# A change to a kernel

A Trainium2 kernel in raw Bass. Each change is traced through the code before it is run; then its result is given, and at the end why.

## The inputs

From the reference program:

~~~python
D_MODEL = 2048
BATCH = 1
SEQ = 256
DEPTH = 1
MIX_WIDTH = D_MODEL
GDN_WIDTH = MIX_WIDTH // 2
GDN_HEAD_DIM = 128
GDN_HEADS = GDN_WIDTH // GDN_HEAD_DIM
GDN_CHUNK = 64
CONV_WIDTH = 4
RG_WIDTH = MIX_WIDTH - GDN_WIDTH
RG_BLOCKS = 8
RG_BLOCK_DIM = RG_WIDTH // RG_BLOCKS
LRU_C = 8.0
N_GROUPS = 4
EXPERTS_PER_GROUP = 8
N_EXPERTS = N_GROUPS * EXPERTS_PER_GROUP
TOP_K = 2
EXPERT_FF = D_MODEL // 4
NORM_EPS = 1e-6
IN_COLS = 4 * GDN_WIDTH + 2 * GDN_HEADS + 2 * RG_WIDTH
kernel_name = "hymba_gdn_rglru_hmoe_block"
~~~

The reference program's inputs, by name, type and shape:

~~~text
x: float32 [1, 256, 2048]
norm_mix_w: float32 [1, 2048]
w_in: float32 [1, 2048, 6160]
gdn_conv_w: float32 [1, 4, 3072]
gdn_a_log: float32 [1, 8]
gdn_dt_bias: float32 [1, 8]
gdn_norm_w: float32 [1, 128]
rg_conv_w: float32 [1, 4, 1024]
rg_conv_b: float32 [1, 1024]
rg_w_rgate: float32 [1, 8, 128, 128]
rg_b_rgate: float32 [1, 1024]
rg_w_igate: float32 [1, 8, 128, 128]
rg_b_igate: float32 [1, 1024]
rg_lambda: float32 [1, 1024]
rg_norm_w: float32 [1, 1024]
w_out: float32 [1, 2048, 2048]
norm_ffn_w: float32 [1, 2048]
router_w_group: float32 [1, 2048, 4]
router_b_group: float32 [1, 4]
router_w_expert: float32 [1, 2048, 32]
router_b_expert: float32 [1, 32]
expert_w1: float32 [1, 32, 2048, 512]
expert_w3: float32 [1, 32, 2048, 512]
expert_w2: float32 [1, 32, 512, 2048]
norm_final_w: float32 [2048]
~~~

## The kernel

This version passes the check below. Parts that the changes do not touch are left out, as marked.

~~~python
from contextlib import ExitStack
import numpy as np
# ... lines 3 to 8 stand in the diff
ACT = mybir.ActivationFunctionType
AX = mybir.AxisListType
P = 128
D = 2048
T = 256
NT = T // P
KD = D // P
NH = 8
HD = 128
CH = 64
NC = T // CH
TAPS = 4
GW = NH * HD
NG = 4
EG = 8
NE = NG * EG
# ... lines 25 to 30 stand in the diff
GELU_C = 0.044715
GELU_S = 0.7978845608028654
HD2 = D // 2
NP = NE // 2
# ... lines 35 to 38 left out
C_TRI = C_LV + LEVELS * P
# ... lines 40 to 42 left out
C_SEL = C_GRP + NE
# ... lines 44 to 74 left out
        self.eng, self.sem, self.base, self.n = eng, sem, 0, 0
# ... lines 76 to 90 left out
def build(nc, ins, out, slots=SLOTS):
    (x, norm_mix_w, w_in, gdn_conv_w, gdn_a_log, gdn_dt_bias, gdn_norm_w, rg_conv_w, rg_conv_b, rg_w_rgate,
     rg_b_rgate, rg_w_igate, rg_b_igate, rg_lambda, rg_norm_w, w_out, norm_ffn_w, router_w_group,
     router_b_group, router_w_expert, router_b_expert, expert_w1, expert_w3, expert_w2, norm_final_w, const) = ins
    with ExitStack() as ctx:
        def sb(name, shape, dt=F32):
            return ctx.enter_context(nc.sbuf_tensor(name, shape, dt))
# ... lines 98 to 103 stand in the diff
        mixT = sb("mixT", [P, KD, T])
        cst = sb("cst", [P, C_END])
        ye = sb("ye", [P, 2, 1024])
        misc = sb("misc", [P, 2688])
        class Region:
            def __init__(self, ap, size):
                self.ap, self.size, self.at = ap, size, 0
            def take(self, *dims):
                n = int(np.prod(dims))
                a = self.ap[:, self.at:self.at + n]
                self.at += n
                assert self.at <= self.size, (self.at, self.size)
                if len(dims) == 1:
# ... lines 117 to 124 stand in the diff
        th = R1.take(3, T)
        nat = R1.take(2, NT, HD)
        rhs = R1.take(2, NT, HD)
# ... lines 128 to 142 stand in the diff
        xc = R2.take(T)
        gg = R2.take(T)
# ... lines 145 to 150 left out
        S = R3.take(HD)
        rgw = R3.take(2, P)
        prm = sb("prm", [P, NQ, NH])
# ... lines 154 to 156 left out
        mixw = sb("mixw", [P, KD])
        ss4 = sb("ss4", [P, 4])
        sd4 = sb("sd4", [P, 4])
        r4 = sb("r4", [P, 4])
        eps_c = sb("eps_c", [P, 2])
# ... lines 162 to 169 stand in the diff
        bar = R0.take(12, T)
        tkn = R0.take(4, NT, 16)
# ... lines 172 to 180 stand in the diff
        wffn = ye[:, :, :].rearrange("p a b -> p (a b)")
        rw = fw[:, 6144:6144 + KD * 36].rearrange("p (k n) -> p k n", k=KD)
        rb = fw[:, 6720:6756]
        R4 = Region(fw[:, 6756:8192], 1436)
        lg = R4.take(NT, 8)
        le = R4.take(NT, NE)
        lm = R4.take(NT, NE)
        oh = R4.take(2, NT, NE)
# ... lines 189 to 192 left out
        slot = R4.take(NT, NE + 2)
        gate = R4.take(NT, NE)
# ... lines 195 to 197 left out
        R5 = Region(mixT[:, :, :].rearrange("p a b -> p (a b)"), 4096)
        y_pair = ye[:, :, :]
        hs = R5.take(FF)
# ... lines 201 to 205 left out
        R6 = Region(hT[:, :, :].rearrange("p a b -> p (a b)"), 4096)
        xT = R6.take(KD, P)
        junk2 = R6.take(D)
        ident = cst[:, C_ID:C_ID + P]
        ones = cst[:, C_ONE:C_ONE + P]
        s_cst = sem("s_cst")
# ... lines 212 to 218 stand in the diff
        s_xss = sem("s_xss")
        s_xh = sem("s_xh")
        s_xT = sem("s_xT")
        s_hT = sem("s_hT")
        s_hTa = sem("s_hTa")
# ... lines 224 to 231 left out
        s_prm = sem("s_prm")
        s_proj = sem("s_proj")
# ... lines 234 to 236 left out
        s_evac = sem("s_evac")
# ... lines 238 to 277 left out
        s_rt = sem("s_rt")
        s_mix = sem("s_mix")
# ... lines 280 to 287 stand in the diff
        s_rw = sem("s_rw")
        s_hss = sem("s_hss")
# ... lines 290 to 323 left out
        w_in_v = w_in[0].rearrange("(k p) n -> p k n", p=P)
        BLOCK_COL = [0, GW, 2 * GW, 3 * GW, 4 * GW + 2 * NH, 5 * GW + 2 * NH]
        x_v = x[0].rearrange("(t p) d -> p t d", p=P)
        w_out_v = w_out[0].rearrange("(k p) n -> p k n", p=P)
# ... lines 328 to 330 left out
        def _(sp):
            sp.dma_start(xn, x_v).then_inc(s_x, 16)
            sp.dma_start(cst[:, :], const).then_inc(s_cst, 16)
            rv = [(vec[0:96, 0, :], gdn_conv_w[0].rearrange("j (b h p) -> (j b h) p", p=P, h=NH)),
# ... lines 335 to 343 left out
                sp.dma_start(to, of).then_inc(s_vec, 16)
            sp.dma_start(wba, w_in_v[:, :, 4 * GW:4 * GW + 2 * NH]).then_inc(s_wba, 16)
# ... lines 346 to 397 stand in the diff
                with sp.Fori(1, NE) as e:
                    for piece in range(6):
                        sp.wait_ge(s_ed, (r * NE + e - 1) * 6 + piece + 1)
                        load_expert(e, piece)
                with sp.If(r + 1 < rounds):
                    for piece in range(6):
                        sp.wait_ge(s_ed, (r * NE + NE - 1) * 6 + piece + 1)
                        load_expert(0, piece)
                sp.nop()
            for t in range(NT):
                sp.wait_ge(s_fin, t + 1)
                sp.dma_start(out_v[:, t], x2[:, t]).then_inc(s_out, 16)
            sp.wait_ge(s_out, 16 * NT)
        @block.tensor
        def _(pe):
            def mm(o, l, r, start, stop):
                return nc.tensor.matmul(o, l, r, start=start, stop=stop, skip_group_check=True)
# ... lines 415 to 420 left out
            for k2 in range(KD // 2):
                if k2 == 0:
                    pe.wait_ge(s_xh, NT)
                if k2 >= 4:
                    pe.wait_ge(s_hT if k2 % 2 == 0 else s_hTa, (k2 - 4) // 2 + 1)
                for k in range(2):
                    for t in range(NT):
                        l = tr(bank[k2 % 4][:, (k * NT + t) * P:(k * NT + t + 1) * P],
                               xn[:, t, (2 * k2 + k) * P:(2 * k2 + k + 1) * P])
                l.then_inc(s_xT, 1)
            pe.wait_ge(s_hT, 4)
            pe.wait_ge(s_hTa, 4)
            pe.wait_ge(s_wba, 16)
# ... lines 434 to 447 stand in the diff
            def heads(h, fill):
                pe.wait_ge(s_rgw, h * 32 + 32)
                pe.wait_ge(s_rx, h + 1)
                mm(bank[5][:, 0:T], rgw[:, 0, :], xc, True, True)
                mm(bank[5][:, T:], rgw[:, 1, :], xc, True, True).then_inc(s_rgmm, 1)
# ... lines 453 to 460 left out
                mm(bank[6][:, :], cst[0:16, C_ONE:C_ONE + P], rsel[:, :, :].rearrange("p a b -> p (a b)"), True, True)\
# ... lines 462 to 475 left out
                pe.wait_ge(s_atm, h * LEVELS + 1)
# ... lines 477 to 480 left out
                for lv in range(1, LEVELS):
                    pe.wait_ge(s_atm, h * LEVELS + lv + 1)
                    pe.wait_ge(s_T, h * LEVELS + lv)
# ... lines 484 to 487 left out
                    pe.wait_ge(s_Pc, h * (LEVELS - 1) + lv)
# ... lines 489 to 493 left out
                pe.wait_ge(s_T, h * LEVELS + LEVELS)
# ... lines 495 to 500 left out
                for c in range(NC):
                    t, lo = c // 2, c % 2 * CH
                    hi = lo + CH
                    l = mm(bank[5][lo:hi, 0:P], tt[lo:hi, t, 1, lo:hi], rhs[lo:hi, 0, t, :], True, c == 0)
                    if c:
                        pe.wait_ge(s_nw, h + 1)
                        pe.wait_ge(s_S, h * 3 + c)
                        l = mm(bank[5][lo:hi, 0:P], nwT[:, c * CH:(c + 1) * CH], S, False, True)
# ... lines 509 to 511 left out
                    if c < NC - 1:
                        mm(bank[4][:, 0:HD], kdec[lo:hi, t, :], vn[lo:hi, t, :], True, True)
                    if c:
                        pe.wait_ge(s_qg, h + 1)
                        mm(bank[7][:, c * CH:(c + 1) * CH], S, qg[:, c * CH:(c + 1) * CH], True, False)
                    mm(bank[7][:, c * CH:(c + 1) * CH], vn[lo:hi, t, :], aa[lo:hi, t, 0, lo:hi], c == 0, True)\
                        .then_inc(s_o, 1)
                    fill(3)
# ... lines 520 to 525 stand in the diff
            for q in range(4):
                for t in range(NT):
# ... lines 528 to 530 left out
            with pe.Fori(1, NH) as i:
                steps = project(i)
                def fill(n):
                    for _ in range(n):
                        next(steps, None)
# ... lines 536 to 566 stand in the diff
                    pe.wait_ge(s_hn, NT)
                    pe.wait_ge(s_x2, 4)
                if k2 >= 4:
                    pe.wait_ge(s_h2T if k2 % 2 == 0 else s_h2Ta, (k2 - 4) // 2 + 1)
                for k in range(2):
                    for t in range(NT):
# ... lines 573 to 579 stand in the diff
                for k in range(KD):
                    l = mm(bank[4][:, t * 64:t * 64 + NG + NE], hT[:, k, t * P:(t + 1) * P], rw[:, k, :],
                           k == 0, k == KD - 1)
            l.then_inc(s_lgt, 1)
            pe.wait_ge(s_oh, 1)
            for t in range(NT):
                for u in range(t + 1):
                    for q in range(2):
                        mm(bank[5][:, t * NE:(t + 1) * NE], cst[:, C_TRI:C_TRI + P] if u == t else ones,
                           oh[:, q, u, :], u == 0 and q == 0, u == t and q == 1)
            for u in range(NT):
                for q in range(2):
                    l = mm(bank[5][:, 2 * NE:3 * NE], ones, oh[:, q, u, :], u == 0 and q == 0, u == 1 and q == 1)
# ... lines 593 to 605 left out
            def combine(m):
# ... lines 607 to 609 left out
                for i in range(8):
# ... lines 611 to 613 left out
                    mm(bank[6 + i % 2][:, :], placeT[:, col // 2, t * P:(t + 1) * P],
                       y_pair[:, col // 2, col % 2 * 512:col % 2 * 512 + 512], True, True).then_inc(s_comb, 1)
            def pair(n, r, p, first):
# ... lines 617 to 619 left out
                for j in range(2):
                    e = pe.snap(n * 2 + j)
                    for half in range(2):
                        for which in range(2):
                            pe.wait_ge(s_ew[half * 2 + which], e * 16 + 16)
                        for k in range(KD // 2):
# ... lines 626 to 632 stand in the diff
                    pe.wait_ge(s_hs, e + 1)
                    for k in range(FC):
                        l = tr(bank[3][:, k * P:(k + 1) * P], hs[:, k * P:(k + 1) * P])
                    l.then_inc(s_HT, 1)
                    if j == 0 and not first:
# ... lines 638 to 646 left out
                        pe.wait_ge(s_yeD, n * 2 + 1)
                    pe.wait_ge(s_g, e + 1)
# ... lines 649 to 655 stand in the diff
                                l = mm(bank[4 + i][side * 64:side * 64 + 64, :], gT[:, k, :],
                                       w2[:, k % 2, col:col + 512], k == 0, k == FC - 1)
                        if k % 2:
                            l.then_inc(s_ed, 1)
            with pe.Fori(0, rounds) as r:
                pair(pe.snap(r * NP), r, 0, True)
                with pe.Fori(1, NP) as p:
# ... lines 663 to 665 left out
        def _(act):
# ... lines 667 to 669 left out
            for t in range(NT):
                link(act.activation(junk, xn[:, t], ACT.Square, accum_out=stat[:, t:t + 1]))
            act.activation(stat[:, 2:4], stat[:, 0:2], ACT.Sqrt, scale=1.0 / D, bias=eps_c[:, 0:1]).then_inc(s_xss, 1)
            act.wait_ge(s_par, 1)
            for k2 in range(1, KD // 2, 2):
                act.wait_ge(s_xT, k2 + 1)
                for k in range(2):
# ... lines 677 to 682 stand in the diff
            act.activation(lamt[:, 1], lamt[:, 0], ACT.Exp, scale=-1.0).then_inc(s_lex, 1)
            act.wait_ge(s_ba, 1)
# ... lines 685 to 690 left out
            def evac(h, b):
                act.wait_ge(s_proj, h * 6 + b + 1)
                src = bank[b % 2][:, 0:T]
# ... lines 694 to 703 stand in the diff
                act.wait_ge(s_sel, h + 1)
                act.activation(lru[:, 0], bank[5][:, 0:T], ACT.Tanh, scale=0.5, bias=ph_bias(0)).then_inc(s_ri, 1)
# ... lines 706 to 728 left out
                for lv in range(1, LEVELS):
                    act.wait_ge(s_P, h * LEVELS + lv + 1)
                    act.activation(pm, bank[3][:, T:].rearrange("p (t i) -> p t i", t=NT), ACT.Copy).then_inc(s_Pc, 1)
                    if lv == 2:
                        tanh_next(0)
                        evac_next(1)
                    if lv == 4:
                        tanh_next(1)
                evac_next(2)
                act.wait_ge(s_w, h + 1)
                act.activation(nwT, bank[6][:, 0:T], ACT.Copy, scale=-1.0).then_inc(s_nw, 1)
                for c in range(NC):
                    lo = c % 2 * CH
                    act.wait_ge(s_v, h * NC + c + 1)
                    act.activation(vn[lo:lo + CH, c // 2, :], bank[5][lo:lo + CH, 0:P], ACT.Copy).then_inc(s_vn, 1)
# ... lines 744 to 749 stand in the diff
                act.activation(sq[:, 0], bank[7][:, 0:T], ACT.Square).then_inc(s_sq, 1)
                act.wait_ge(s_nss, h + 1)
                act.activation(rr, bank[4][:, :].rearrange("p (a b) -> p a b", a=2), ACT.Sqrt,
                               scale=1.0 / HD, bias=eps_c[:, 0:1]).then_inc(s_rt, 1)
                evac_next(4)
                evac_next(5)
# ... lines 756 to 761 left out
            PER = 4
            with act.Fori(1, NH) as i:
# ... lines 764 to 770 stand in the diff
            act.activation(stat[:, 2:4], stat[:, 0:2], ACT.Sqrt, scale=1.0 / D, bias=eps_c[:, 0:1]).then_inc(s_hss, 1)
            for k2 in range(1, KD // 2, 2):
                act.wait_ge(s_h2mm, k2 + 1)
                act.activation(hT[:, 2 * k2:2 * k2 + 2, :], bank[k2 % 4][:, :].rearrange("p (k i) -> p k i", k=2),
                               ACT.Copy).then_inc(s_h2Ta, 1)
            act.wait_ge(s_gex, 1)
            for t in range(NT):
                act.activation(le[:, t, 0:NG], lg[:, t, 0:NG], ACT.Exp, bias=gts[:, t, 0:1],
# ... lines 779 to 783 left out
            with act.Fori(0, rounds) as r:
                with act.Fori(0, NP) as p:
                    n = act.snap(r * NP + p)
                    for q in (1, 3):
                        act.wait_ge(s_xg, n * 4 + q + 1)
                        act.activation(xT[:, q * 4:q * 4 + 4, :], bank[1][:, :].rearrange("p (k i) -> p k i", k=4),
                                       ACT.Copy).then_inc(s_xeA, 1)
                    for j in range(2):
                        e = act.snap(n * 2 + j)
                        act.wait_ge(s_ed, e * 6 + 4)
                        act.activation(hs, bank[2][:, :], ACT.Copy).then_inc(s_hs, 1)
# ... lines 795 to 812 left out
        def _(dve):
# ... lines 814 to 834 left out
            V.tensor_copy(prm[:, 0:Q_BR, :], bank[7][:, 0:Q_BR * NH].rearrange("p (q h) -> p q h", h=NH))
            V.tensor_scalar(prm[:, Q_BR:Q_LAM, :], bank[7][:, Q_BR * NH:Q_LAM * NH].rearrange("p (q h) -> p q h", h=NH),
# ... lines 837 to 841 left out
            for t in range(NT):
                V.tensor_scalar(xn[:, t], xn[:, t], stat[:, 4 + t:5 + t], None, ALU.mult).then_inc(s_xh, 1)
            for k2 in range(0, KD // 2, 2):
                dve.wait_ge(s_xT, k2 + 1)
                for k in range(2):
# ... lines 847 to 852 stand in the diff
            V.tensor_scalar(prm[:, Q_LAM, :], lamt[:, 4], -0.5 * 8.0, None, ALU.mult)
            B = [bar[0:16, i] for i in range(12)]
            dve.wait_ge(s_bath, 1)
            dve.wait_ge(s_alog, 32)
            link(V.tensor_scalar(B[9], B[0], 0.5, 0.5, ALU.mult, ALU.add))
            link(V.tensor_scalar(B[1], bank[4][0:16, 0:T], par16[0:16, 1:2], None, ALU.add))
# ... lines 859 to 864 left out
            link(V.tensor_tensor(B[5], B[4], B[6], ALU.add))
            link(V.tensor_scalar(B[6], B[5], par16[0:16, 3:4], None, ALU.mult))
            link(V.tensor_tensor_scan(B[8], cmask[0:16, :], B[6], 0.0, ALU.mult, ALU.add))
            link(V.tensor_copy(rows[:, 0], B[8]))
            b8 = B[8].rearrange("p (c i) -> p c i", c=NC)
            V.tensor_tensor(B[7].rearrange("p (c i) -> p c i", c=NC), b8[:, :, CH - 1:CH].broadcast_to([16, NC, CH]),
                            b8, ALU.subtract).then_inc(s_barow, 1)
            def conv_taps(h, o, src, q, step):
# ... lines 873 to 886 left out
                i.then_inc(step, 1)
            def params(h):
                link(V.tensor_copy(pc[:, 0:Q_BR], prm[:, 0:Q_BR, h]))
            def conv(h, b):
                dve.wait_ge(s_evac, h * 6 + b + 1)
                conv_taps(h, cq[:, b], th[:, b], b, s_conv)
            def silu(h, b):
                dve.wait_ge(s_th, h * 3 + b + 1)
                V.scalar_tensor_tensor(cq[:, b], th[:, b], 1.0, cq[:, b], ALU.add, ALU.mult).then_inc(s_silu, 1)
            def conv_rx(h):
                dve.wait_ge(s_evac, h * 6 + 5)
                conv_taps(h, xc, xr, "rx", s_rx)
            def silu_z(h):
                V.scalar_tensor_tensor(sz, thz, 1.0, zr, ALU.add, ALU.mult)
            def select(h):
                link(V.tensor_copy(ph[:, :], prm[:, :, h]))
# ... lines 903 to 909 stand in the diff
                for t in range(NT):
                    V.tensor_scalar(gexp[:, t], bank[6][:, t * P:(t + 1) * P], ph[:, Q_GC + t:Q_GC + t + 1], 0.0,
                                    ALU.subtract, ALU.min)
                V.tensor_tensor(bm, bank[6][:, T:].rearrange("p (t i) -> p t i", t=NT),
                                cst[:, C_MS:C_MS + P].rearrange("p (a i) -> p a i", a=1).broadcast_to([P, NT, P]),
                                ALU.mult).then_inc(s_diff, 1)
                dve.wait_ge(s_ri, h * 2 + 2)
                V.tensor_scalar(lru[:, 2], lru[:, 0], 1.0, ph[:, Q_LAM:Q_LAM + 1], ALU.add, ALU.mult).then_inc(s_la, 1)
                dve.wait_ge(s_ss, h + 1)
                link(V.reciprocal(r4[:, :], sd4[:, :]))
                V.tensor_tensor(nat.rearrange("p b t i -> p (b t) i"), bank[2][:, :].rearrange("p (q i) -> p q i", q=4),
                                r4[:, :].rearrange("p (q a) -> p q a", a=1).broadcast_to([P, 4, P]), ALU.mult)\
                    .then_inc(s_nat, 1)
                V.tensor_tensor(rhs[:, 0], bank[3][:, 0:T].rearrange("p (t i) -> p t i", t=NT),
                                ph[:, Q_VB:Q_VB + NT].rearrange("p (q a) -> p q a", a=1).broadcast_to([P, NT, P]),
# ... lines 925 to 928 left out
                V.scalar_tensor_tensor(lru[:, 5], lru[:, 4], 1.0, lru[:, 5], ALU.add, ALU.mult).then_inc(s_m2, 1)
# ... lines 930 to 935 left out
                V.tensor_tensor(aa.rearrange("p t b i -> p (t b i)"), bank[5][:, :],
                                dec.rearrange("p t b i -> p (t b i)"), ALU.mult).then_inc(s_aa, 1)
                pre(0)
                idb = ident.rearrange("p (a i) -> p a i", a=1).broadcast_to([P, NT, P])
                dve.wait_ge(s_atm, h * LEVELS + 1)
                link(V.tensor_tensor(tt[:, :, 1, :], idb, atm[:, 0], ALU.subtract))
                dve.wait_ge(s_P, h * LEVELS + 1)
                V.tensor_tensor(tt[:, :, 0, :], idb, bank[3][:, T:].rearrange("p (t i) -> p t i", t=NT),
                                ALU.subtract).then_inc(s_T, 1)
                link(V.scalar_tensor_tensor(lru[:, 1], lru[:, 1], 1.0, xc, ALU.add, ALU.mult))
                dve.wait_ge(s_mu, h + 1)
# ... lines 947 to 952 stand in the diff
                                    bank[2][:, :], ALU.subtract).then_inc(s_T, 1)
                    if lv == 2:
# ... lines 955 to 960 stand in the diff
                        V.tensor_copy(S, bank[4][:, 0:HD]).then_inc(s_S, 1)
                    else:
                        V.scalar_tensor_tensor(S, S, egb[:, c * CH + CH - 1:c * CH + CH], bank[4][:, 0:HD],
                                               ALU.mult, ALU.add).then_inc(s_S, 1)
                    if c == 0:
# ... lines 966 to 971 stand in the diff
                link(V.reciprocal(rr.rearrange("p a b -> p (a b)"), rr.rearrange("p a b -> p (a b)")))
                V.tensor_tensor(mixT[:, h, :], qg, rr[:, 0], ALU.mult).then_inc(s_mix, 1)
                V.scalar_tensor_tensor(mixT[:, h + NH, :], lru[:, 1], ph[:, Q_RGN:Q_RGN + 1], rr[:, 1],
                                       ALU.mult, ALU.mult).then_inc(s_mix, 1)
# ... lines 976 to 983 stand in the diff
            V.tensor_copy(prm[:, Q_GC:Q_GC + NT, :], tkn[:, 0, :, NH:])
            V.tensor_scalar(prm[:, Q_VB:Q_VB + NT, :], tkn[:, 1, :, 0:NH], 0.5, None, ALU.mult)
            V.tensor_copy(prm[:, Q_KDEC:Q_KDEC + NT, :], tkn[:, 3, :, NH:])
            V.tensor_tensor(prm[:, Q_KB:Q_KB + NT, :], tkn[:, 1, :, 0:NH], tkn[:, 2, :, NH:], ALU.mult)\
                .then_inc(s_prm, 1)
            dve.wait_ge(s_prm, 1)
            select(0)
            with dve.Fori(1, NH) as i:
                link.enter(i - 1, PER_DVE)
                def pre(n):
# ... lines 994 to 996 left out
                    elif n == 1:
                        silu(i, 0)
                        conv(i, 1)
                    elif n == 2:
                        silu(i, 1)
                    elif n == 3:
# ... lines 1003 to 1021 stand in the diff
            link(V.reciprocal(stat[:, 4:6], stat[:, 2:4]))
            for t in range(NT):
                V.scalar_tensor_tensor(hn[:, t], x2[:, t], stat[:, 4 + t:5 + t], wffn, ALU.mult, ALU.mult)\
                    .then_inc(s_hn, 1)
            for k2 in range(0, KD // 2, 2):
                dve.wait_ge(s_h2mm, k2 + 1)
                V.tensor_copy(hT[:, 2 * k2:2 * k2 + 2, :], bank[k2 % 4][:, :].rearrange("p (k i) -> p k i", k=2))\
# ... lines 1029 to 1031 left out
            rbb = rb.rearrange("p (a i) -> p a i", a=1).broadcast_to([P, NT, NG + NE])
            link(V.tensor_tensor(lg[:, :, 0:NG], lgp[:, :, 0:NG], rbb[:, :, 0:NG], ALU.add))
            link(V.tensor_tensor(le, lgp[:, :, NG:NG + NE], rbb[:, :, NG:], ALU.add))
# ... lines 1035 to 1084 left out
            def adds(m):
                for i in range(8):
# ... lines 1087 to 1089 left out
                    V.tensor_tensor(x2c, x2c, bank[6 + i % 2][:, :], ALU.add).then_inc(s_add[t], 1)
            def pair(n, p, first):
# ... lines 1092 to 1096 left out
                for j in range(2):
                    e = dve.snap(n * 2 + j)
                    dve.wait_ge(s_eth, e + 1)
                    V.scalar_tensor_tensor(eth, eth, 1.0, b3[:, :, 0:SLOTS], ALU.add, ALU.mult).then_inc(s_u, 1)
# ... lines 1101 to 1123 left out
            with dve.Fori(0, rounds) as r:
# ... lines 1125 to 1127 left out
                with dve.Fori(1, NP) as p:
                    pair(dve.snap(r * NP + p), p, False)
# ... lines 1130 to 1135 stand in the diff
                V.scalar_tensor_tensor(x2[:, t], x2[:, t], stat[:, 4 + t:5 + t], wfin, ALU.mult, ALU.mult)\
                    .then_inc(s_fin, 1)
        @block.gpsimd
        def _(pool):
            G = nc.gpsimd
            def heads(h):
                pool.wait_ge(s_exp, h * 2 + 2)
                mq = cst[:, C_MQ:C_MQ + P].rearrange("p (a i) -> p a i", a=1).broadcast_to([P, NT, P])
                G.tensor_tensor(dec[:, :, 0, :], gexp, mq, ALU.mult).then_inc(s_dec, 1)
                G.tensor_tensor(dec[:, :, 1, :], gexp, bm, ALU.mult).then_inc(s_dec, 1)
                pool.wait_ge(s_nat, h + 1)
                for o, q in ((rhs[:, 1], Q_KB), (kdec, Q_KDEC)):
                    G.tensor_tensor(o, nat[:, 1], ph[:, q:q + NT].rearrange("p (q a) -> p q a", a=1)
                                    .broadcast_to([P, NT, P]), ALU.mult).then_inc(s_kb, 1)
                pool.wait_ge(s_aa, h + 1)
# ... lines 1151 to 1159 stand in the diff
        "expert_w2", "norm_final_w"]
def kernel(**inputs):
    import numpy as _np
    import concourse.bacc as _bacc
    from concourse import mybir as _mybir
    from concourse.bass_utils import run_bass_kernel_spmd as _run
# ... lines 1166 to 1177 left out
~~~

## The check

Each version is built for the chip and then run in the instruction-level simulator with its race detector on. The run must end, and the outputs must be finite and agree with the reference within bounds. A version can fail by a data race, a semaphore race, a deadlock, NaN or inf, wrong values, a read of memory that it has not written, or a refusal by the build. The simulator fills memory that was never written with NaN and refuses most reads of bytes that still belong to an earlier tile.

## Change 1, to the kernel above

~~~diff
--- before.py
+++ after.py
@@ -3,6 +3,7 @@
 import concourse.bass as bass
 from concourse import mybir
 F32 = mybir.dt.float32
+F32R = mybir.dt.float32r
 I32 = mybir.dt.int32
 U32 = mybir.dt.uint32
 ALU = mybir.AluOpType
@@ -25,6 +26,11 @@
 FF = 512
 FC = FF // P
 SLOTS = 64
+PIECE = 2048
+RING = 3
+SPLIT = 1280
+WOUT = [(n, c) for n in range(4) for c in (0, 2)] + [(n, c) for n in range(4) for c in (1, 3)]
+EW_AT = [5, 2, 3, 4, 0, 1]
 LEVELS = 6
 EPS = 1e-6
 QSCALE = float(HD) ** -0.5
@@ -98,6 +104,9 @@
         def sem(name):
             return ctx.enter_context(nc.semaphore(name))
         bank = [ctx.enter_context(nc.psum_tensor(f"bank{i}", [P, 512], F32)) for i in range(8)]
+        with nc.sbuf_tensor("act_parts", [P, 2, KD, T], F32R) as ap_, nc.sbuf_tensor("w_parts", [P, RING, 2, PIECE],
+                                                                                    F32R) as wp_:
+            parts, wparts = ap_, wp_
         ew = sb("ew", [P, 6, 4096])
         fw = sb("fw", [P, 6 * 2048])
         hT = sb("hT", [P, KD, T])
@@ -117,8 +126,9 @@
                     return a
                 names = "abcd"[:len(dims)]
                 return a.rearrange(f"p ({' '.join(names)}) -> p {' '.join(names)}", **dict(zip(names, dims)))
-        fws = fw[:, :].rearrange("p (s k n) -> p s k n", s=6, k=KD)
-        R1 = Region(ew[:, 4:6, :].rearrange("p a b -> p (a b)"), 8192)
+        raw = fw[:, 0:RING * PIECE].rearrange("p (s n) -> p s n", s=RING)
+        R1 = Region(ew[:, 5, :], 4096)
+        R1b = Region(hT[:, :, :].rearrange("p a b -> p (a b)"), 4096)
         R2 = Region(ye[:, :, :].rearrange("p a b -> p (a b)"), 2048)
         R3 = Region(misc[:, :], 2688)
         cq = R1.take(3, T)
@@ -128,15 +138,15 @@
         kdec = R1.take(NT, HD)
         qkT = R1.take(NT, 2, P)
         dec = R1.take(NT, 2, P)
-        aa = R1.take(NT, 2, P)
-        atm = R1.take(LEVELS, NT, P)
-        tt = R1.take(NT, 2, P)
-        pm = R1.take(NT, P)
-        nwT = R1.take(T)
-        vn = R1.take(NT, HD)
-        qg = R1.take(T)
+        aa = R1b.take(NT, 2, P)
+        atm = R1b.take(LEVELS, NT, P)
+        tt = R1b.take(NT, 2, P)
+        pm = R1b.take(NT, P)
+        nwT = R1b.take(T)
+        vn = R1b.take(NT, HD)
+        qg = R1b.take(T)
         egb = R1.take(T)
-        sq = R1.take(2, T)
+        sq = R1b.take(2, T)
         rr = R2.take(2, T)
         gexp = R2.take(NT, P)
         bm = R2.take(NT, P)
@@ -162,8 +172,8 @@
         stat = sb("stat", [P, 8])
         rows = sb("rows", [16, 2, T])
         rsel = sb("rsel", [16, 2, T])
-        R0 = Region(ew[:, 0:4, :].rearrange("p a b -> p (a b)"), 16384)
-        xn = R0.take(NT, D)
+        xn = mixT[:, :, :].rearrange("p (t k) i -> p t (k i)", t=NT)
+        R0 = Region(fw[:, RING * PIECE:], 6144)
         junk = R0.take(D)
         wba = R0.take(KD, 16)
         vec = R0.take(2, P)
@@ -172,9 +182,6 @@
         lamt = R0.take(6, NH)
         par16 = R0.take(4)
         cmask = R0.take(T)
-        wq_slot = [ew[:, 0:2, :], ew[:, 2:4, :], None, ew[:, 0:2, :]]
-        wq_view = [None if a is None else a.rearrange("p a (k n) -> p (a k) n", n=512) for a in wq_slot]
-        wq_view[2] = fw[:, 0:8192].rearrange("p (k n) -> p k n", n=512)
         x2 = fw[:, 8192:12288].rearrange("p (t d) -> p t d", t=NT)
         hn = fw[:, 0:4096].rearrange("p (t d) -> p t d", t=NT)
         wfin = fw[:, 4096:6144]
@@ -212,7 +219,17 @@
         s_x = sem("s_x")
         s_vec = sem("s_vec")
         s_wba = sem("s_wba")
-        s_win = [sem(f"s_win{b}") for b in range(6)]
+        s_win = [sem(f"s_win{b}") for b in range(RING)]
+        s_high = sem("s_high")
+        s_restD = sem("s_restD")
+        s_restP = sem("s_restP")
+        s_hH = sem("s_hH")
+        s_hL = sem("s_hL")
+        s_mixH = sem("s_mixH")
+        s_mixL = sem("s_mixL")
+        s_mixLP = sem("s_mixLP")
+        s_x2e = sem("s_x2e")
+        s_wfin = sem("s_wfin")
         s_rgw = sem("s_rgw")
         s_init = sem("s_init")
         s_vecT = sem("s_vecT")
@@ -280,8 +297,6 @@
         l_dve = sem("l_dve")
         l_act = sem("l_act")
         l_pool = sem("l_pool")
-        s_wo = [sem(f"s_wo{n}") for n in range(4)]
-        s_wod = sem("s_wod")
         s_x2r = sem("s_x2r")
         s_x2 = sem("s_x2")
         s_wffn = sem("s_wffn")
@@ -346,52 +361,53 @@
             sp.wait_ge(s_init, 1)
             sp.dma_start(par16[8:16, 0:1], gdn_a_log.rearrange("a h -> h a")).then_inc(s_alog, 16)
             sp.dma_start(par16[8:16, 1:2], gdn_dt_bias.rearrange("a h -> h a")).then_inc(s_alog, 16)
+            def slot_free(g):
+                sp.wait_ge(s_restD, g - RING + 1)
+                sp.wait_ge(s_restP, g - RING + 1)
             def load_block(h, b):
-                sp.dma_start(fws[:, b], w_in_v[:, :, bass.ds(h * P + BLOCK_COL[b], P)]).then_inc(s_win[b], 16)
+                sp.dma_start(raw[:, b % RING].rearrange("p (k n) -> p k n", k=KD),
+                             w_in_v[:, :, bass.ds(h * P + BLOCK_COL[b], P)]).then_inc(s_win[b % RING], 16)
             def load_rg(h):
                 sp.dma_start(rgw[:, 0, :], rg_w_rgate[0, h]).then_inc(s_rgw, 16)
                 sp.dma_start(rgw[:, 1, :], rg_w_igate[0, h]).then_inc(s_rgw, 16)
             for b in range(6):
+                if b >= RING:
+                    slot_free(b)
                 load_block(0, b)
             load_rg(0)
+            sp.wait_ge(s_prm, 1)
+            sp.dma_start(x2, x_v).then_inc(s_x2r, 16)
+            sp.dma_start(rw[:, :, 0:NG], router_w_group[0].rearrange("(k p) n -> p k n", p=P)).then_inc(s_rw, 16)
+            sp.dma_start(rw[:, :, NG:], router_w_expert[0].rearrange("(k p) n -> p k n", p=P)).then_inc(s_rw, 16)
+            sp.dma_start(rb[:, 0:NG], router_b_group.broadcast_to([P, NG])).then_inc(s_rw, 16)
+            sp.dma_start(rb[:, NG:], router_b_expert.broadcast_to([P, NE])).then_inc(s_rw, 16)
             with sp.Fori(1, NH) as h:
                 for b in range(6):
-                    sp.wait_ge(s_proj, (h - 1) * 6 + b + 1)
+                    slot_free(h * 6 + b)
                     load_block(h, b)
                 sp.wait_ge(s_rgmm, h)
                 load_rg(h)
-            for n in range(4):
-                if n == 0:
-                    sp.wait_ge(s_prm, 1)
-                if n == 2:
-                    sp.wait_ge(s_proj, NH * 6)
-                    sp.dma_start(x2, x_v).then_inc(s_x2r, 16)
-                if n == 3:
-                    sp.wait_ge(s_wod, 1)
-                sp.dma_start(wq_view[n], w_out_v[:, :, n * 512:(n + 1) * 512]).then_inc(s_wo[n], 16)
-            sp.wait_ge(s_mix, 2 * NH)
-            sp.dma_start(wffn, norm_ffn_w.broadcast_to([P, D])).then_inc(s_wffn, 16)
+            for m, (n, c) in enumerate(WOUT):
+                slot_free(NH * 6 + m)
+                sp.dma_start(raw[:, m % RING].rearrange("p (k n) -> p k n", k=4),
+                             w_out_v[:, c * 4:c * 4 + 4, n * 512:(n + 1) * 512]).then_inc(s_win[m % RING], 16)
+                if m == 10:
+                    sp.wait_ge(s_mix, 2 * NH)
+                    sp.dma_start(wffn, norm_ffn_w.broadcast_to([P, D])).then_inc(s_wffn, 16)
             def load_expert(e, piece):
                 half, which = piece // 2, piece % 2
                 if piece < 4:
                     src = (expert_w1, expert_w3)[which][0, e].rearrange("(c k p) n -> p c k n", p=P, c=2)[:, half]
-                    dst = ew[:, piece].rearrange("p (k n) -> p k n", n=FF)
+                    dst = ew[:, EW_AT[piece]].rearrange("p (k n) -> p k n", n=FF)
                 else:
                     src = expert_w2[0, e].rearrange("(c k p) n -> p c k n", p=P, c=2)[:, which]
-                    dst = ew[:, piece].rearrange("p (k n) -> p k n", n=D)
+                    dst = ew[:, EW_AT[piece]].rearrange("p (k n) -> p k n", n=D)
                 sp.dma_start(dst, src).then_inc(s_ew[piece], 16)
-            sp.wait_ge(s_wod, 2)
-            for piece in (2, 3, 4, 5):
+            load_expert(0, 0)
+            sp.wait_ge(s_proj, NH * 6 + 16)
+            for piece in range(1, 6):
                 load_expert(0, piece)
-            sp.wait_ge(s_wod, 3)
-            sp.dma_start(wfin, norm_final_w.rearrange("(a d) -> a d", a=1).broadcast_to([P, D])).then_inc(s_rw, 16)
-            sp.dma_start(rw[:, :, 0:NG], router_w_group[0].rearrange("(k p) n -> p k n", p=P)).then_inc(s_rw, 16)
-            sp.dma_start(rw[:, :, NG:], router_w_expert[0].rearrange("(k p) n -> p k n", p=P)).then_inc(s_rw, 16)
-            sp.dma_start(rb[:, 0:NG], router_b_group.broadcast_to([P, NG])).then_inc(s_rw, 16)
-            sp.dma_start(rb[:, NG:], router_b_expert.broadcast_to([P, NE])).then_inc(s_rw, 16)
-            sp.wait_ge(s_wod, 4)
-            for piece in (0, 1):
-                load_expert(0, piece)
+            sp.dma_start(wfin, norm_final_w.rearrange("(a d) -> a d", a=1).broadcast_to([P, D])).then_inc(s_wfin, 16)
             sp.wait_ge(s_nr, 1)
             rounds = sp.value_load(nrounds[0:1, 0:1], min_val=1, max_val=T // CAP)
             with sp.Fori(0, rounds) as r:
@@ -434,14 +450,20 @@
             for k in range(KD):
                 l = mm(bank[4][0:16, 0:T], wba[:, k, :], hT[:, k, :], k == 0, k == KD - 1)
             l.then_inc(s_ba, 1)
+            def wait_piece(g):
+                pe.wait_ge(s_restD, g + 1)
+                pe.wait_ge(s_restP, g + 1)
             def project(h):
                 for b in range(6):
                     o = bank[b % 2][:, 0:T]
-                    pe.wait_ge(s_win[b], h * 16 + 16)
+                    wait_piece(h * 6 + b)
                     if b >= 2 or not isinstance(h, int):
                         pe.wait_ge(s_evac, h * 6 + b - 1)
+                    w = wparts[:, b % RING].rearrange("p a (k n) -> p a k n", k=KD)
                     for k in range(KD):
-                        l = mm(o, fws[:, b, k, :], hT[:, k, :], k == 0, k == KD - 1)
+                        mm(o, w[:, 0, k, :], parts[:, 0, k, :], k == 0, False)
+                        mm(o, w[:, 0, k, :], parts[:, 1, k, :], False, False)
+                        l = mm(o, w[:, 1, k, :], parts[:, 0, k, :], False, k == KD - 1)
                         if k == KD - 1:
                             l.then_inc(s_proj, 1)
                         yield
@@ -520,6 +542,7 @@
                 fill(4)
                 pe.wait_ge(s_sq, h * 2 + 2)
                 mm(bank[4][:, :], ones, sq.rearrange("p a b -> p (a b)"), True, True).then_inc(s_nss, 1)
+            pe.wait_ge(s_hL, 4)
             for _ in project(0):
                 pass
             pe.wait_ge(s_eg, 1)
@@ -536,31 +559,44 @@
                 heads(i - 1, fill)
                 for _ in steps:
                     pass
-            def wo(n, chunks, last):
-                for c in chunks:
+            def wo(m, o, first, last):
+                n, c = WOUT[m]
+                wait_piece(NH * 6 + m)
+                w = wparts[:, m % RING].rearrange("p a (k n) -> p a k n", k=4)
+                for k in range(4):
                     for t in range(NT):
-                        l = mm(bank[2 * n + t][:, :], mixT[:, c, t * P:(t + 1) * P], wq_view[n][:, c, :],
-                               c == 0, c == KD - 1)
-                        if last and c == chunks[-1] and t == NT - 1:
-                            l.then_inc(s_wod, 1)
+                        a = [parts[:, q, c * 4 + k, t * P:(t + 1) * P] for q in range(2)]
+                        mm(o[t][:, :], a[0], w[:, 0, k, :], first and k == 0, False)
+                        mm(o[t][:, :], a[0], w[:, 1, k, :], False, False)
+                        l = mm(o[t][:, :], a[1], w[:, 0, k, :], False, last and k == 3)
+                        if k == 3 and t == NT - 1:
+                            l.then_inc(s_proj, 1)
                         yield
-            pe.wait_ge(s_wo[0], 16)
-            pe.wait_ge(s_mix, 2 * (NH - 1))
-            pe.wait_ge(s_evac, NH * 6)
-            early = [c for c in range(KD) if c % NH != NH - 1]
-            steps = wo(0, early, False)
+            def early():
+                pe.wait_ge(s_evac, NH * 6)
+                for m in range(8):
+                    if m < 2:
+                        pe.wait_ge(s_mixL, m + 1)
+                    elif m % 2 == 0:
+                        pe.wait_ge(s_x2e, m // 2)
+                    yield from wo(m, bank[0:2], m % 2 == 0, m % 2 == 1)
+            steps = early()
+            asked, given = 0, 0
             def fill_w(n):
-                for _ in range(n):
-                    next(steps, None)
+                nonlocal asked, given
+                asked += n
+                while given < min(64, asked * 64 // 79):
+                    next(steps)
+                    given += 1
             heads(NH - 1, fill_w)
             for _ in steps:
                 pass
-            pe.wait_ge(s_mix, 2 * NH)
-            for _ in wo(0, [NH - 1, KD - 1], True):
-                pass
-            for n in range(1, 4):
-                pe.wait_ge(s_wo[n], 16)
-                for _ in wo(n, list(range(KD)), True):
+            pe.wait_ge(s_mixLP, 2)
+            pe.wait_ge(s_mixL, 3)
+            pe.wait_ge(s_x2e, 4)
+            for m in range(8, 16):
+                n = (m - 8) // 2
+                for _ in wo(m, bank[2 * n:2 * n + 2], m % 2 == 0, m % 2 == 1):
                     pass
             for k2 in range(KD // 2):
                 if k2 == 0:
@@ -573,7 +609,7 @@
                         l = tr(bank[k2 % 4][:, (k * NT + t) * P:(k * NT + t + 1) * P],
                                hn[:, t, (2 * k2 + k) * P:(2 * k2 + k + 1) * P])
                 l.then_inc(s_h2mm, 1)
-            pe.wait_ge(s_rw, 16 * 5)
+            pe.wait_ge(s_rw, 16 * 4)
             pe.wait_ge(s_h2T, 4)
             pe.wait_ge(s_h2Ta, 4)
             for t in range(NT):
@@ -626,7 +662,7 @@
                             for which in range(2):
                                 l = mm(bank[2][which * 64:which * 64 + 64, :],
                                        xT[:, half * 8 + k, j * SLOTS:(j + 1) * SLOTS],
-                                       ew[:, half * 2 + which].rearrange("p (k n) -> p k n", n=FF)[:, k, :],
+                                       ew[:, EW_AT[half * 2 + which]].rearrange("p (k n) -> p k n", n=FF)[:, k, :],
                                        half == 0 and k == 0, half == 1 and k == KD // 2 - 1)
                                 if k == KD // 2 - 1:
                                     l.then_inc(s_ed, 1)
@@ -649,7 +685,7 @@
                     for k in range(FC):
                         if k % 2 == 0:
                             pe.wait_ge(s_ew[4 + k // 2], e * 16 + 16)
-                        w2 = ew[:, 4 + k // 2].rearrange("p (k n) -> p k n", n=D)
+                        w2 = ew[:, EW_AT[4 + k // 2]].rearrange("p (k n) -> p k n", n=D)
                         for i in range(2):
                             for side in range(2):
                                 col = (side ^ j) * HD2 + i * 512
@@ -677,6 +713,17 @@
                     l = act.activation(hT[:, 2 * k2 + k, :], bank[k2 % 4][:, k * T:(k + 1) * T], ACT.Copy,
                                        scale=mixw[:, 2 * k2 + k:2 * k2 + k + 1])
                 l.then_inc(s_hTa, 1)
+            for c in range(4):
+                act.wait_ge(s_hT, c + 1)
+                act.wait_ge(s_hTa, c + 1)
+                act.activation(parts[:, 0, c * 4:c * 4 + 4, :], hT[:, c * 4:c * 4 + 4, :], ACT.Copy).then_inc(s_hH, 1)
+            def high(g, slot, use):
+                act.wait_ge(s_win[slot], use * 16)
+                if not (isinstance(g, int) and g < RING):
+                    act.wait_ge(s_proj, g - RING + 1)
+                act.activation(wparts[:, slot, 0, :], raw[:, slot], ACT.Copy).then_inc(s_high, 1)
+            for g in range(RING):
+                high(g, g, 1)
             act.wait_ge(s_alog, 32)
             act.activation(par16[0:16, 2:3], par16[0:16, 0:1], ACT.Exp).then_inc(s_lex, 1)
             act.wait_ge(s_par, 2)
@@ -694,10 +741,13 @@
                 if b == 3:
                     act.activation(thz, src, ACT.Tanh, scale=0.5)
                 act.activation((th[:, 0], th[:, 1], th[:, 2], zr, xr, gg)[b], src, ACT.Copy).then_inc(s_evac, 1)
+                high(h * 6 + b + RING, b % RING, h * 2 + b // RING + 2)
             def tanh_half(h, b):
                 act.wait_ge(s_conv, h * 3 + b + 1)
                 act.activation(th[:, b], cq[:, b], ACT.Tanh, scale=0.5).then_inc(s_th, 1)
-            def heads(h, evac_next, tanh_next):
+            def heads(h, evac_next, tanh_next, mix=None):
+                if mix is not None:
+                    mix()
                 act.wait_ge(s_evac, h * 6 + 6)
                 act.activation(gl2, gg, ACT.Square, scale=GELU_C ** 0.5).then_inc(s_gsq, 1)
                 act.wait_ge(s_rgmm, h + 1)
@@ -744,6 +794,8 @@
                     if c == 1:
                         tanh_next(2)
                         evac_next(3)
+                    if c == 3 and mix is not None:
+                        high_out(8)
                 act.wait_ge(s_y, h + 1)
                 act.activation(sq[:, 1], lru[:, 1], ACT.Square, scale=0.5).then_inc(s_sq, 1)
                 act.wait_ge(s_o, h * NC + NC)
@@ -764,7 +816,24 @@
                 link.enter(i - 1, PER)
                 heads(i - 1, lambda b: evac(i, b), lambda b: tanh_half(i, b))
                 link.leave(NH - 1)
-            heads(NH - 1, lambda b: None, lambda b: None)
+            def high_out(m):
+                high(NH * 6 + m, m % RING, NH * 2 + m // RING + 1)
+            def mix_high():
+                act.wait_ge(s_proj, NH * 6)
+                act.wait_ge(s_mix, 2 * NH - 2)
+                for lo, hi in ((0, 4), (8, 12), (4, 7), (12, 15)):
+                    act.activation(parts[:, 0, lo:hi, :], mixT[:, lo:hi, :], ACT.Copy).then_inc(s_mixH, 1)
+            at = {("e", 0): 3, ("e", 1): 4, ("t", 1): 5, ("e", 2): 6, ("e", 3): 7}
+            def high_at(key):
+                if key in at:
+                    high_out(at[key])
+            heads(NH - 1, lambda b: high_at(("e", b)), lambda b: high_at(("t", b)), mix_high)
+            act.wait_ge(s_mix, 2 * NH)
+            act.activation(parts[:, 0].rearrange("p (a b) t -> p a b t", b=NH)[:, :, NH - 1, :],
+                           mixT[:, :, :].rearrange("p (a b) t -> p a b t", b=NH)[:, :, NH - 1, :], ACT.Copy)\
+                .then_inc(s_mixH, 1)
+            for m in range(9, 16):
+                high_out(m)
             act.wait_ge(s_x2, 4)
             for t in range(NT):
                 link(act.activation(hn[:, t], x2[:, t], ACT.Square, accum_out=stat[:, t:t + 1]))
@@ -847,6 +916,16 @@
                     l = V.tensor_scalar(hT[:, 2 * k2 + k, :], bank[k2 % 4][:, k * T:(k + 1) * T],
                                         mixw[:, 2 * k2 + k:2 * k2 + k + 1], None, ALU.mult)
                 l.then_inc(s_hT, 1)
+            for c in range(4):
+                dve.wait_ge(s_hH, c + 1)
+                V.tensor_tensor(parts[:, 1, c * 4:c * 4 + 4, :], hT[:, c * 4:c * 4 + 4, :],
+                                parts[:, 0, c * 4:c * 4 + 4, :], ALU.subtract).then_inc(s_hL, 1)
+            def rest(g, slot):
+                dve.wait_ge(s_high, g + 1)
+                V.tensor_tensor(wparts[:, slot, 1, 0:SPLIT], raw[:, slot, 0:SPLIT], wparts[:, slot, 0, 0:SPLIT],
+                                ALU.subtract).then_inc(s_restD, 1)
+            for g in range(RING):
+                rest(g, g)
             dve.wait_ge(s_lex, 2)
             log1p(lamt[:, 3], lamt[:, 1], lamt[:, 4], lamt[:, 5], lamt[:, 0])
             link(V.tensor_tensor(lamt[:, 4], lamt[:, 2], lamt[:, 3], ALU.add))
@@ -903,7 +982,7 @@
                 link(V.tensor_scalar(rsel[:, 0], rows[:, 0], cst[0:16, bass.ds(h + (C_SEL + NH), 1)], None, ALU.mult))
                 V.tensor_scalar(rsel[:, 1], rows[:, 1], cst[0:16, bass.ds(h + C_SEL, 1)], None, ALU.mult)\
                     .then_inc(s_sel, 1)
-            def heads(h, pre):
+            def heads(h, pre, between):
                 dve.wait_ge(s_gsq, h + 1)
                 V.scalar_tensor_tensor(gl2, gl2, 1.0, gg, ALU.add, ALU.mult).then_inc(s_gv, 1)
                 dve.wait_ge(s_exp, h * 2 + 1)
@@ -947,6 +1026,7 @@
                 link(V.scalar_tensor_tensor(lru[:, 2], lru[:, 1], 0.5, lru[:, 4], ALU.mult, ALU.mult))
                 link(V.tensor_tensor_scan(lru[:, 0], lru[:, 3], lru[:, 2], 0.0, ALU.mult, ALU.add))
                 V.tensor_tensor(lru[:, 1], lru[:, 0], gg, ALU.mult).then_inc(s_y, 1)
+                between("levels", 0)
                 for lv in range(1, LEVELS):
                     dve.wait_ge(s_U, h * (LEVELS - 1) + lv)
                     V.tensor_tensor(tt.rearrange("p t b i -> p (t b i)"), tt.rearrange("p t b i -> p (t b i)"),
@@ -955,6 +1035,7 @@
                         pre(1)
                     if lv == 4:
                         pre(2)
+                    between("levels", lv)
                 for c in range(NC - 1):
                     dve.wait_ge(s_o, h * NC + c + 1)
                     if c == 0:
@@ -966,6 +1047,7 @@
                         pre(3)
                     if c == 2:
                         pre(4)
+                    between("chunks", c)
                 dve.wait_ge(s_sq, h * 2 + 2)
                 link(V.scalar_tensor_tensor(qg, bank[7][:, 0:T], gnw[:, 0:1], sz, ALU.mult, ALU.mult))
                 dve.wait_ge(s_rt, h + 1)
@@ -976,8 +1058,12 @@
             params(0)
             for b in range(3):
                 conv(0, b)
+                rest(b + 3, b)
                 silu(0, b)
+            rest(6, 0)
             conv_rx(0)
+            rest(7, 1)
+            rest(8, 2)
             silu_z(0)
             dve.wait_ge(s_tokT, 1)
             link(V.tensor_copy(tkn, bank[7][:, 0:P].rearrange("p (q t i) -> p q t i", q=4, t=NT)))
@@ -1003,19 +1089,51 @@
                         conv(i, 2)
                     elif n == 4:
                         silu(i, 2)
-                heads(i - 1, pre)
+                at = {("levels", 0): 3, ("levels", 2): 4, ("levels", 5): 5, ("chunks", 1): 6}
+                def between(what, n):
+                    if (what, n) in at:
+                        rest(i * 6 + at[what, n], at[what, n] % RING)
+                heads(i - 1, pre, between)
                 conv_rx(i)
+                rest(i * 6 + 7, 1)
+                rest(i * 6 + 8, 2)
                 silu_z(i)
                 select(i)
                 link.leave(NH - 1)
-            heads(NH - 1, lambda n: None)
-            dve.wait_ge(s_x2r, 16)
-            for n in range(4):
-                dve.wait_ge(s_wod, n + 1)
+            def rest_out(m):
+                rest(NH * 6 + m, m % RING)
+            def mix_rest(n, view):
+                dve.wait_ge(s_mixH, n)
+                V.tensor_tensor(view(parts[:, 1]), view(mixT[:, :, :]), view(parts[:, 0]), ALU.subtract)\
+                    .then_inc(s_mixL, 1)
+            def add_out(n, o, step):
                 for t in range(NT):
                     l = V.tensor_tensor(x2[:, t, n * 512:(n + 1) * 512], x2[:, t, n * 512:(n + 1) * 512],
-                                        bank[2 * n + t][:, :], ALU.add)
-                l.then_inc(s_x2, 1)
+                                        o[t][:, :], ALU.add)
+                l.then_inc(step, 1)
+            def add_early(n):
+                dve.wait_ge(s_proj, NH * 6 + 2 * n + 2)
+                add_out(n, bank[0:2], s_x2e)
+            def between(what, n):
+                if what == "levels":
+                    {0: lambda: (rest_out(3), add_early(0)), 1: lambda: None, 2: lambda: rest_out(4),
+                     3: lambda: add_early(1), 4: lambda: rest_out(5), 5: lambda: rest_out(6)}[n]()
+                else:
+                    {0: lambda: add_early(2), 1: lambda: rest_out(7), 2: lambda: rest_out(8)}[n]()
+            dve.wait_ge(s_x2r, 16)
+            mix_rest(1, lambda a: a[:, 0:4, :])
+            mix_rest(2, lambda a: a[:, 8:12, :])
+            heads(NH - 1, lambda n: None, between)
+            mix_rest(5, lambda a: a.rearrange("p (a b) t -> p a b t", b=NH)[:, :, NH - 1, :])
+            add_early(3)
+            dve.wait_ge(s_x2e, 4)
+            for m in range(9, 12):
+                rest_out(m)
+            for n in range(4):
+                dve.wait_ge(s_proj, NH * 6 + 8 + 2 * n + 2)
+                add_out(n, bank[2 * n:2 * n + 2], s_x2)
+                for m in range(12 + 2 * n, min(14 + 2 * n, 16)):
+                    rest_out(m)
             link(V.memset(lg, -3.0e38))
             dve.wait_ge(s_hss, 1)
             dve.wait_ge(s_wffn, 16)
@@ -1130,6 +1248,7 @@
                 adds(dve.snap(r * NP + (NP - 1)))
                 link(V.tensor_scalar(slot, slot, -float(CAP), None, ALU.add))
                 link.leave(rounds)
+            dve.wait_ge(s_wfin, 16)
             for t in range(NT):
                 dve.wait_ge(s_frt, t + 1)
                 link(V.reciprocal(stat[:, 4 + t:5 + t], stat[:, 2 + t:3 + t]))
@@ -1151,9 +1270,24 @@
                 for lv in range(LEVELS):
                     m = cst[:, C_LV + lv * P:C_LV + (lv + 1) * P].rearrange("p (a i) -> p a i", a=1)
                     G.tensor_tensor(atm[:, lv], aa[:, :, 1, :], m.broadcast_to([P, NT, P]), ALU.mult).then_inc(s_atm, 1)
+            def rest(g, slot):
+                pool.wait_ge(s_high, g + 1)
+                G.tensor_tensor(wparts[:, slot, 1, SPLIT:], raw[:, slot, SPLIT:], wparts[:, slot, 0, SPLIT:],
+                                ALU.subtract).then_inc(s_restP, 1)
             pool.wait_ge(s_cst, 16)
-            with pool.Fori(0, NH) as h:
-                heads(h)
+            for g in range(9):
+                rest(g, g % RING)
+            with pool.Fori(1, NH) as i:
+                heads(i - 1)
+                for b in range(6):
+                    rest(i * 6 + b + RING, b % RING)
+            heads(NH - 1)
+            for n, lo, hi in ((3, 4, 7), (4, 12, 15)):
+                pool.wait_ge(s_mixH, n)
+                G.tensor_tensor(parts[:, 1, lo:hi, :], mixT[:, lo:hi, :], parts[:, 0, lo:hi, :], ALU.subtract)\
+                    .then_inc(s_mixLP, 1)
+            for m in range(RING, 16):
+                rest(NH * 6 + m, m % RING)
 _INS = ["x", "norm_mix_w", "w_in", "gdn_conv_w", "gdn_a_log", "gdn_dt_bias", "gdn_norm_w", "rg_conv_w", "rg_conv_b",
         "rg_w_rgate", "rg_b_rgate", "rg_w_igate", "rg_b_igate", "rg_lambda", "rg_norm_w", "w_out", "norm_ffn_w",
         "router_w_group", "router_b_group", "router_w_expert", "router_b_expert", "expert_w1", "expert_w3",
~~~

### Trace

1. The diff in order.
 - Constants PIECE 2048, RING 3, SPLIT 1280, WOUT (16 entries), EW_AT.
 - `act_parts` and `w_parts` are allocated, released, then followed by `ew`.
 - `fws` becomes `raw` (3 slots in fw); R1 shrinks to `ew[:, 5]`; R1b overlays hT; xn moves to mixT; R0 moves to fw from 6144.
 - Semaphores: `s_win` becomes 3; s_high, s_restD, s_restP, s_hH, s_hL, s_mixH, s_mixL, s_mixLP, s_x2e, s_wfin are added; s_wo and s_wod go.
 - SP: `slot_free`, ring loads, an early x2/router load behind s_prm, w_out pieces, expert loads reordered.
 - PE: `wait_piece`, three matmuls per product, `wo` in banks 0/1 during the last head, then banks 0 to 7.
 - ACT: `high` copies, one inside each `evac`, and mixT copies.
 - DVE and Pool: `rest` subtractions, `between`, and out-projection adds.

2. Aliasing. act_parts holds 2*16*256 = 8192 floats, w_parts 3*2*2048 = 12288; together 20480 = five ew pieces. If `ew` takes the released address, ew 0:2 is parts, ew 2:5 is wparts, and ew 5 is separate. Does R1 fit in 4096? cq 768, th 768, nat 512, rhs 512, kdec 256, qkT 512, dec 512, egb 256: exactly 4096. R1b: aa 512, atm 1536, tt 512, pm 256, nwT 256, vn 256, qg 256, sq 512: also 4096. R0: junk 2048, wba 256, vec 256, bar 3072, tkn 128, lamt 48, par16 4, cmask 256 = 6068, under 6144. The regions fit.

3. Can head 0 write aa into hT while hT is still read? The low parts are read on DVE after `dve.wait_ge(s_hH, c + 1)`, so the ACT reads are done. The wba matmuls end in s_ba, on which the row work feeding the head depends. That overlay holds.

4. Ring arithmetic. `slot_free(g)` asks both rest counters for g-2. Piece g-3 raises each to g-2, so raw is free. `high(g)` waits s_proj >= g-2, which is PE finishing piece g-3, so wparts is free. DMA counts: slot 0 carries g = 0, 3, 6, with s_win[0] reaching 16, 32, 48. `high(h * 6 + b + RING, b % RING, h * 2 + b // RING + 2)` at h=0, b=0 asks 2*16 = 32, matching g=3. At h=0, b=3 it is g=6, slot 0, use 0+1+2 = 3, hence 48. At h=7, b=5 it is g=50 (m=2), use 17, and w_out piece 2 is load 17 of slot 2. All indices agree.

5. First trips, in SP order. `for b in range(6)` loads g=0..5; b=3..5 wait rest counts 1..3. DVE gives `for g in range(RING): rest(g, g)`, and Pool starts its nine rests. ACT gives `high(g, g, 1)` for g=0..2. Those loads go through, leaving s_win = [32, 32, 32]. Next comes `load_rg(0)` and then `sp.wait_ge(s_prm, 1)`. Only after that does `with sp.Fori(1, NH) as h` load g=6, the third load of slot 0. Is g=6 needed before s_prm rises?

6. DVE order in the prologue: `params(0)`; for b=0..2 conv, `rest(b + 3, b)`, silu; then `rest(6, 0)`; `conv_rx(0)`; `rest(7, 1)`; `rest(8, 2)`; `silu_z(0)`; the s_tokT wait; the tkn copy; the prm copies; and last the prm[Q_KB] write with `.then_inc(s_prm, 1)`. So DVE must pass rest(6), rest(7) and rest(8) before it raises s_prm.

7. `rest(6, 0)` runs `dve.wait_ge(s_high, 7)`. s_high is raised only in `high`, once per piece. Three come from the prologue loop (g=0..2), and evac(0,0..2) gives g=3..5, so the count is 6. The seventh is high(6) in evac(0,3), which first runs `act.wait_ge(s_win[0], 48)`. s_win[0] stands at 32. ACT takes its queue in order and cannot go round it.

8. Who else could raise s_win[0] to 48? Increments appear in `load_block` and in the w_out loop, both on SP. The remaining load_block calls and the w_out loop all stand after `sp.wait_ge(s_prm, 1)`. The loads between it and the Fori raise only s_x2r and s_rw. Hence SP waits for s_prm (DVE), DVE waits for s_high 7 (ACT), and ACT waits for s_win[0] 48 (SP): a closed cycle.

9. Might s_prm rise earlier in an omitted line? The old code used the same wait to protect tkn, bar and the rest of R0 in ew from the w_out loads, and DVE itself waits `s_prm, 1` just after the increment before `select(0)`. An earlier increment would make both waits meaningless. The printed producer is the last prm write, and the cycle needs no other fact.

10. Could Pool break it? Its `rest(6)` also waits `s_high, 7`, so Pool parks there too. PE finishes project(0) with pieces 0..5 as far as s_evac allows: piece 5 needs s_evac 4, raised before high(6) in evac(0,3). PE then stalls on work that ACT or DVE must produce. Nothing there feeds s_win.

11. Would later trips have the same trouble? In the loop, DVE's rest(i*6+3) needs the load of g=i*6+3, which needs rest(i*6), done one trip earlier. SP's `s_rgmm, h` wait comes after block h*6+5 and is met by head h-1. The steady state would run; only the prologue is blocked.

12. The last head and expert loads: pieces 1 to 5 and wfin sit behind `sp.wait_ge(s_proj, NH * 6 + 16)`, and piece 0 goes to ew 5 behind the s_mix 16 wait at m=10. PE waits both rest counters for every piece, so hn and wfin overwrite raw only after its reads. No earlier fault appears in these places, and execution never reaches them.

13. Weighing: the three-way wait depends on no timing. It is met in the prologue on every schedule: s_win[0] stays at 32 against 48 while s_prm stays 0. The forecast is that the run stops with SP, ACT, DVE and Pool waiting for ever.

Verdict before the run: it deadlocks (chance of passing: 3 in 100).

### Result

The version deadlocked.

~~~text
DeadlockException: Deadlock detected!
simulate(): machine quiescent with 28 timeline(s) still parked — deadlock:
  core 0 I-2337: parked on SemWait { wait: SyncWait { sync_type: semaphore, id: 104, ant_name: Some("s_win0"), wait_mode: sem_ge_imm, wait_value: Some(48), wait_reg: None }, receive_overhead_ns: 4 }
  core 0 I-2877: parked on SemWait { wait: SyncWait { sync_type: semaphore, id: 136, ant_name: Some("s_th"), wait_mode: sem_ge_imm, wait_value: Some(3), wait_reg: None }, receive_overhead_ns: 7 }
  core 0 I-3703: parked on SemWait { wait: SyncWait { sync_type: semaphore, id: 107, ant_name: Some("s_high"), wait_mode: sem_ge_imm, wait_value: Some(7), wait_reg: None }, receive_overhead_ns: 35 }
[cut]
~~~

## Trying a fix

Steps 5 to 8 found this cycle: ACT is parked on `s_win0` 48, while SP waits for `s_prm` before load 6. `s_high` 7 fits Pool's `rest(6)`; `s_th` 3 is DVE's `silu(0, 2)`, earlier than step 7 placed DVE. The message is cut.

~~~diff
--- before.py
+++ after.py
@@ -376,4 +376,10 @@
                 load_block(0, b)
             load_rg(0)
+            with sp.Fori(1, NH) as h:
+                for b in range(6):
+                    slot_free(h * 6 + b)
+                    load_block(h, b)
+                sp.wait_ge(s_rgmm, h)
+                load_rg(h)
             sp.wait_ge(s_prm, 1)
             sp.dma_start(x2, x_v).then_inc(s_x2r, 16)
@@ -382,10 +388,4 @@
             sp.dma_start(rb[:, 0:NG], router_b_group.broadcast_to([P, NG])).then_inc(s_rw, 16)
             sp.dma_start(rb[:, NG:], router_b_expert.broadcast_to([P, NE])).then_inc(s_rw, 16)
-            with sp.Fori(1, NH) as h:
-                for b in range(6):
-                    slot_free(h * 6 + b)
-                    load_block(h, b)
-                sp.wait_ge(s_rgmm, h)
-                load_rg(h)
             for m, (n, c) in enumerate(WOUT):
                 slot_free(NH * 6 + m)
~~~

Loads 6 to 8 then wait only for rest counts 4 to 6, which DVE gives before `silu(0, 2)`, so ACT passes 48. The `s_prm` wait still guards R0 against x2 and the router loads. DVE asks for `s_x2r` only before the last head, after SP has left its loop. The risk is a second fault that the deadlock hid, in the last head's fill order or the released buffers. Chance of passing: 80 in 100.

The patched version passed the check.

The patched version passed, so the cycle is gone and no second fault shows in that run; it was not run on a chip. The patch cures the fault: `sp.wait_ge(s_prm, 1)` still guards R0. It gives up the early issue of the x2 and router loads, which now follow the loads of heads 1 to 7. The two hunks are one move. With DVE parked on `s_th`, the printed lines leave only Pool's `rest(6)` for the wait on `s_high` at 7.

## Why change 1 failed

A wait must not stand, on an in-order queue, before a load on which its own signal depends. The rule comes from the code. In the first kernel SP waited for `s_prm` only after all the block loads, and each of the six blocks had its own place in `fws`, so nothing before `s_prm` needed a later load. A chip would hang too: the Trainium skill's page on debugging hangs counts unsatisfiable semaphore waits among the causes.

The trace in hindsight. Steps 5 to 8 decided it, and the cycle they draw is real. The printed part of the message does not show SP's wait on `s_prm`; that link comes from the code, and the patch, which moves only the loads across that wait, bears it out.

Step 8 is loose in "DVE waits for s_high 7 (ACT)". DVE does not get that far: it is parked in `silu(0, 2)`, ahead of `rest(6, 0)`. ACT is still what it waits for, so the cycle closes all the same.

Step 7 took ACT's order in the prologue from lines left out; the park on `s_win0` bears out that ACT stops in `high(6)`. The failure alone left open the aliasing of steps 2 and 3 and the later trips of steps 11 and 12. The patched version keeps those lines and passes, which agrees with these steps.

To carry over. When separate load buffers become a shared ring, check each wait on the loading queue: list which later loads the awaited signal depends on, including prefetches tucked into the consumers' prologue, and see that none is issued behind that wait.
